# A change to a kernel

A Trainium2 kernel in raw Bass. Each change is traced through the code before it is run; then its result is given, and at the end why.

## The inputs

From the reference program:

~~~python
D_MODEL = 1024
BATCH = 1
SEQ = 1024
DEPTH = 1
N_META = 16
CHUNK = 128
HGRN_HEADS = 4
HGRN_HEAD_DIM = 128
HGRN_WIDTH = HGRN_HEADS * HGRN_HEAD_DIM
CONV_GROUPS = 4
CONV_WIDTH_CH = 512
CONV_K = 3
MIX_WIDTH = HGRN_WIDTH + CONV_WIDTH_CH
IN_PROJ_WIDTH = 4 * HGRN_WIDTH + 3 * CONV_WIDTH_CH
N_EXPERTS = 64
TOP_K = 8
EXPERT_FF = 256
SHARED_FF = 256
ROUTED_SCALE = 2.5
EXPERT_BLOCK = 128
EPS = 1e-6
kernel_name = 'hymba_hgrn2_shortconv_moe'
_drawn_inputs = setup_inputs
def setup_inputs(seed: int = 0) -> dict:
    key = jax.random.key(seed)
    ks = jax.random.split(key, 20)
    nrm = jax.random.normal
    return {
        'x': nrm(ks[0], (BATCH, SEQ, D_MODEL), jnp.float32),
        'meta_tokens': nrm(ks[1], (N_META, D_MODEL), jnp.float32),
        'norm_mix_g': 1.0 + 0.02 * nrm(ks[2], (DEPTH, D_MODEL), jnp.float32),
        'w_in': nrm(ks[3], (DEPTH, D_MODEL, IN_PROJ_WIDTH), jnp.float32) * D_MODEL ** -0.5,
        'lb_table': 0.5 * nrm(ks[4], (DEPTH + 1, HGRN_WIDTH), jnp.float32),
        'hgrn_norm_g': 1.0 + 0.02 * nrm(ks[5], (DEPTH, HGRN_WIDTH), jnp.float32),
        'conv_w': nrm(ks[6], (DEPTH, CONV_K, CONV_WIDTH_CH), jnp.float32) * CONV_K ** -0.5,
        'conv_norm_g': 1.0 + 0.02 * nrm(ks[7], (DEPTH, CONV_WIDTH_CH), jnp.float32),
        'w_out': nrm(ks[8], (DEPTH, MIX_WIDTH, D_MODEL), jnp.float32) * MIX_WIDTH ** -0.5,
        'norm_ffn_g': 1.0 + 0.02 * nrm(ks[9], (DEPTH, D_MODEL), jnp.float32),
        'w_router': nrm(ks[10], (DEPTH, D_MODEL, N_EXPERTS), jnp.float32) * D_MODEL ** -0.5,
        'router_bias': 0.01 * nrm(ks[11], (DEPTH, N_EXPERTS), jnp.float32),
        'w_gate_e': nrm(ks[12], (DEPTH, N_EXPERTS, D_MODEL, EXPERT_FF), jnp.float32) * D_MODEL ** -0.5,
        'w_up_e': nrm(ks[13], (DEPTH, N_EXPERTS, D_MODEL, EXPERT_FF), jnp.float32) * D_MODEL ** -0.5,
        'w_down_e': nrm(ks[14], (DEPTH, N_EXPERTS, EXPERT_FF, D_MODEL), jnp.float32) * EXPERT_FF ** -0.5,
        'w_gate_s': nrm(ks[15], (DEPTH, D_MODEL, SHARED_FF), jnp.float32) * D_MODEL ** -0.5,
        'w_up_s': nrm(ks[16], (DEPTH, D_MODEL, SHARED_FF), jnp.float32) * D_MODEL ** -0.5,
        'w_down_s': nrm(ks[17], (DEPTH, SHARED_FF, D_MODEL), jnp.float32) * SHARED_FF ** -0.5,
        'norm_final_g': 1.0 + 0.02 * nrm(ks[18], (D_MODEL,), jnp.float32),
    }
def setup_inputs(seed=0):
    import zlib
    import numpy as np
    out = dict(_drawn_inputs(seed))
    spreads = {}
    factors = {}
    for name, (base, spread) in spreads.items():
        noise = np.random.default_rng([zlib.crc32(name.encode()), seed]).standard_normal(out[name].shape)
        drawn = base * np.exp(spread * noise) if base else spread * noise
        out[name] = __import__('jax').numpy.asarray(drawn.astype(out[name].dtype))
    for name, factor in factors.items():
        out[name] = (out[name] * factor).astype(out[name].dtype)
    return out
~~~

## The kernel

This version passes the check below. Parts that the changes do not touch are left out, as marked.

~~~python
import itertools
import concourse.bass as bass
from concourse import mybir
from contextlib import ExitStack
F32 = mybir.dt.float32
F32R = mybir.dt.float32r
I32 = mybir.dt.int32
ALU = mybir.AluOpType
ACT = mybir.ActivationFunctionType
P = 128
D = 1024
KT = D // P
T = 1024
TT = T // P
META = 16
ALL = META + T
HEADS = 4
HW = HEADS * P
E_N = 64
TOPK = 8
FF = 256
EPS = 1e-6
LEVELS = [64, 32, 16, 8, 4, 2, 1]
CAP = 160
CAP1 = CAP - P
# ... lines 26 to 32 stand in the diff
ROUTED_SCALE = 2.5
COL_Q, COL_F, COL_I, COL_GB, COL_CV = 0, HW, 2 * HW, 3 * HW, 5 * HW
# ... lines 35 to 37 left out
        self.engine, self.sem, self.base, self.k = engine, sem, 0, 0
# ... lines 39 to 44 left out
        self.steps, self.base, self.k = steps, i * steps + self.start, 0
    def leave(self, turns):
        assert self.k == self.steps, (self.k, self.steps)
        self.base, self.k = self.start + turns * self.steps, 0
def bcast(ap, n):
    return ap.rearrange("p (a o) -> p a o", o=1).to_broadcast([ap.shape[0], ap.shape[1], n])
def shared(nc, tensors):
    with ExitStack() as ctx:
        return [ctx.enter_context(nc.sbuf_tensor(name, shape, F32R)) for name, shape in tensors]
def setup(nc, ctx, ins, K):
    def sb(name, shape, dt=F32):
# ... lines 56 to 76 stand in the diff
    w_in = ins["w_in"].rearrange("l (p t) n -> p (l t) n", t=KT)
    x = ins["x"].rearrange("b (j p) n -> p (b j) n", p=P)
    def keep(name, shape, dt=F32):
        return ctx_out.enter_context(nc.sbuf_tensor(name, shape, dt))
    (WI0,) = shared(nc, (("wi_high", [P, KT, HW]),))
    K.G = keep("G", [P, HEADS, T])
    (WI1,) = shared(nc, (("wi_low", [P, KT, HW]),))
    K.QO = keep("QO", [P, HEADS, T])
    K.V = K.place[:, 0:HEADS * ALL].rearrange("p (c t) -> p c t", t=ALL)
    K.ng = keep("ng", [P, 2, HEADS])
    with ExitStack() as ctx:
        def sb(name, shape, dt=F32):
            return ctx.enter_context(nc.sbuf_tensor(name, shape, dt))
        def ps(name, shape):
            return ctx.enter_context(nc.psum_tensor(name, shape, F32))
        sem = lambda n: ctx.enter_context(nc.semaphore(n))
# ... lines 93 to 113 left out
        WS = [[chunk(m[:, k, :]) for k in two] for two, m in (((2, 3), K.WF), ((0, 1), K.WQ))]
        WC = [[chunk(m[:, k, :]) for k in range(2)] for m in (K.WF, WLO)]
# ... lines 116 to 122 stand in the diff
        names = ("Z", "EZ", "SG", "KK", "BB", "QS", "QE", "DK", "KE", "KTS", "VC", "ST", "SCT")
        used = (HEADS + 1) * ALL + T
        placed = (6 * KT * FF - used) // HW
# ... lines 126 to 130 left out
        rest = K.place[:, used + placed * HW:]
# ... lines 132 to 134 left out
        Z, EZ, SG, KK, BB, QS, QE, DK, KE, KTS, VC, ST, SCT = (tile(k, n) for k, n in enumerate(names))
# ... lines 136 to 140 left out
        bank = [ps(f"bank{i}", [P, 512]) for i in range(2)]
# ... lines 142 to 149 left out
        s_xs, s_tr = sem("x_scaled"), sem("x_transposed")
# ... lines 151 to 163 left out
        blank, fill = xs[0], xs[1][:, 0:2 * CAP].rearrange("p (c w) -> p c w", w=2)
# ... lines 165 to 180 left out
        AHEAD = (2 * KT, 3 * KT // 2)
# ... lines 182 to 191 left out
        def _(sp):
# ... lines 193 to 199 left out
            for k in range(2):
                sp.dma_start(K.wi[:, 4 * k:4 * k + 4, :], w_in[:, 4 * k:4 * k + 4, COL_I:COL_I + HW]).then_inc(s_wi[k], 16)
# ... lines 202 to 227 left out
        def _(pool):
# ... lines 229 to 253 left out
            for l, half in enumerate(LEVELS):
                n = 64 // half
                m = masks[:, l, :].rearrange("p (h b r) -> p h b r", h=HEADS, r=half)
                pool.affine_select(out=m, in_=m, compare_op=ALU.is_ge, fill=0.0, base=0,
                                   pattern=[[0, HEADS], [-2 * half, n], [0, half]], channel_multiplier=1).then_inc(s_cst0, 1)
                pool.wait_ge(s_cst0, 3 + l)
                pool.affine_select(out=m, in_=m, compare_op=ALU.is_ge, fill=0.0, base=half - 1,
                                   pattern=[[0, HEADS], [2 * half, n], [0, half]], channel_multiplier=-1).then_inc(s_cst, 1)
# ... lines 262 to 310 left out
        def _(pe):
# ... lines 312 to 315 left out
            def turned(c):
                n = rows_of(c)
                pe.wait_ge(s_xs, c + 1)
                if c >= 2:
                    pe.wait_ge(s_ev, c - 1)
                rows = xs[c % 2][0:n, :].rearrange("p (k t) -> p t k", t=KT)
                for t in range(KT):
                    last = pe.transpose(pt[2 * (c % 2) + t // 4][:, t % 4, 0:n], rows[:, t, :], K.ident[0:n, 0:n])
                last.then_inc(s_tr, 1)
            def values(j):
# ... lines 326 to 328 left out
                for t in range(KT):
                    if j == 0 and t % 2 == 0:
                        pe.wait_ge(s_wsl, t // 2 + 1)
                    if j == TT:
                        out, rows = bank[j % 2][0:META, :], [m[:, t, 0:META] for m in (K.XH, K.XL)]
                    else:
                        out, rows = bank[j % 2][:, :], [m[:, t, META + j * P:META + j * P + P] for m in (K.XH, K.XL)]
# ... lines 336 to 381 left out
            def turn(hh, r, ahead):
                i = hh * 2 + r
                NS = len(LEVELS) + 1
                def level(l):
# ... lines 386 to 391 left out
                    else:
# ... lines 393 to 395 left out
                        W = WW[l % 2]
                        for h in range(HEADS):
                            late = W[:, h, :].rearrange("p (b z r) -> p b z r", z=2, r=half)[:, :, 1, :]
# ... lines 399 to 643 left out
        def _(dve):
            step = Chain(dve, s_d)
            tt, ts, stt = nc.vector.tensor_tensor, nc.vector.tensor_scalar, nc.vector.scalar_tensor_tensor
# ... lines 647 to 718 left out
            def gate(n):
# ... lines 720 to 760 left out
            def turn(i, ahead):
# ... lines 762 to 775 left out
                def keep_scores(l):
# ... lines 777 to 779 left out
                    _, late = halves(SCT[:, :, :], half)
# ... lines 781 to 830 left out
def phase_out_route(nc, ins, K, xn2_d, acc_d, tbl_d):
# ... lines 832 to 834 left out
    with ExitStack() as ctx:
        def sb(name, shape, dt=F32):
            return ctx.enter_context(nc.sbuf_tensor(name, shape, dt))
        def ps(name, shape):
            return ctx.enter_context(nc.psum_tensor(name, shape, F32))
        sem = lambda n: ctx.enter_context(nc.semaphore(n))
        wo = sb("wo", [P, KT, D])
        wds = K.SW[:, 4 * D:6 * D].rearrange("p (f n) -> p f n", f=2)
        gffn = K.SW[:, 6 * D:7 * D]
        H = [K.SW[:, 7 * D:8 * D], sb("H1", [P, D])[:, :]] + K.slot
        NH = len(H)
# ... lines 846 to 848 left out
        X2 = [work[:, (2 + i) * D:(3 + i) * D] for i in range(2)]
# ... lines 850 to 852 left out
        tail = K.place[:, 2 * HEADS * ALL + 3 * D:]
        wr = tail[:, 0:KT * E_N].rearrange("p (t n) -> p t n", t=KT)
        bias = tail[:, KT * E_N:(KT + 1) * E_N]
        sh = sb("sh", [P, 2 * TT])
        SC, BI, RE, MK, MS, GT, SL = (sb(n, [P, E_N]) for n in ("SC", "BI", "RE", "MK", "MS", "GT", "SL"))
        T1, trash = (K.SW[:, 8 * D + k * E_N:8 * D + (k + 1) * E_N] for k in range(2))
        e0 = sb("e0", [P, E_N])
        m8, s8 = sb("m8", [P, TOPK]), sb("s8", [P, TOPK])
# ... lines 861 to 880 stand in the diff
        gub = ps("gub", [P, 4, P])
        sm = ps("sm", [P, 4 * E_N])
        s_w, s_ws = sem("router_in"), sem("shared_in")
        s_wo, s_c = [sem(f"wo_in{i}") for i in range(2)], sem("gffn_in")
        s_h = [sem(f"h_in{i}") for i in range(NH)]
        s_k0, s_k = sem("patterns_cleared"), sem("patterns_set")
        s_sig, s_ag, s_ix = sem("sigmoids"), sem("slots_written"), sem("indices_ready")
        s_sq, s_ms, s_rt = sem("squares"), sem("mean_squares"), sem("roots")
        s_y, s_op, s_h2 = sem("mixed"), sem("out_projected"), sem("residual_added")
        s_s2, s_r2, s_x2 = sem("squares_summed2"), sem("root2"), sem("xn2_ready")
        s_t2, s_e2 = sem("xn2_turned"), sem("xn2_kept")
        s_xw = [sem(f"xn2_written{i}") for i in range(2)]
        s_lg, s_sc, s_mk, s_ga, s_rk, s_sl = (sem(n) for n in ("logits", "scores_r", "chosen", "gates_r", "ranks", "ranks_read"))
        s_pay, s_sca, s_ti = sem("payload"), sem("table_scattered"), sem("table_in")
        s_gu, s_sg, s_hs, s_yd, s_a = (sem(n) for n in ("shared_gate_up", "sig_shared", "hidden_shared", "shared_out", "acc_tile"))
        s_ao = K.s_ao
        s_all, s_ct, s_row, s_er = sem("all_chosen"), sem("counted"), sem("item_rows"), sem("experts_row")
        s_tx, s_tp, s_pre = sem("rest_repeated"), sem("table_turned"), sem("first_weights_in")
        s_d = sem("dve_steps2")
        block = ctx.enter_context(nc.Block())
# ... lines 901 to 907 stand in the diff
        K.rows_kept = 16 * (TT - len(SLOT_TILES))
        def gu_of(j):
            return ms[0] if j == TT - 2 else gub
# ... lines 911 to 913 left out
        def _(sp):
            for k in range(2):
                sp.dma_start(wo[:, :, 512 * k:512 * k + 512], w_out[:, :, 512 * k:512 * k + 512]).then_inc(s_wo[k], 16)
            sp.dma_start(H[0], x[:, 0, :]).then_inc(s_h[0], 16)
            sp.dma_start(gffn[:, :], ins["norm_ffn_g"].to_broadcast([P, D])).then_inc(s_c, 16)
            sp.dma_start(wr, ins["w_router"].rearrange("l (p t) n -> p (l t) n", t=KT)).then_inc(s_w, 16)
            sp.dma_start(bias, ins["router_bias"].to_broadcast([P, E_N])).then_inc(s_w, 16)
            for j in range(1, NH):
                sp.dma_start(H[j], x[:, j, :]).then_inc(s_h[j], 16)
# ... lines 923 to 925 left out
            def write_acc(j):
                sp.wait_ge(s_a, j + 1)
                sp.dma_start(accv[:, j, :], H[j % NH]).then_inc(s_ag if j in SLOT_TILES else s_ao, 16)
            for j in range(TT):
                if j >= 5:
                    write_acc(j - 5)
                    if j - 5 + NH < TT:
                        sp.wait_ge(s_ao, 16 * (j - 4))
                        sp.dma_start(H[j - 5], x[:, j - 5 + NH, :]).then_inc(s_h[j - 5], 16)
                sp.wait_ge(s_x2, j + 1)
                sp.dma_start(xn2v[:, j, :], X2[j % 2]).then_inc(s_xw[j % 2], 16)
# ... lines 937 to 945 left out
            sp.wait_ge(s_pre, 16 * 5)
# ... lines 947 to 953 stand in the diff
            pool.iota(pidx[:, :], [[0, 1]], base=-E_N, channel_multiplier=1, allow_small_or_imprecise_dtypes=True).then_inc(s_k, 1)
# ... lines 955 to 968 stand in the diff
                    pool.indirect_dma_start(tbl_d, bass.IndirectOffsetOnAxis(ap=si[:, j * TOPK + k:j * TOPK + k + 1], axis=0),
# ... lines 970 to 972 left out
            pool.indirect_dma_start(tbl.rearrange("i c w -> i (c w)"), None, tbl_rows,
# ... lines 974 to 983 stand in the diff
            done = {"turn": 0, "down": 0}
# ... lines 985 to 992 left out
            def project(j, half, part):
# ... lines 994 to 999 left out
                rows = slice(j * P, j * P + P)
# ... lines 1001 to 1006 left out
            def turn(j):
                pe.wait_ge(s_x2, j + 1)
                if j:
# ... lines 1010 to 1016 stand in the diff
                done["turn"] += 1
# ... lines 1018 to 1026 left out
            def ranks(j):
                if j == 0:
                    pe.wait_ge(s_k, N_SET)
# ... lines 1030 to 1033 left out
                last.then_inc(s_rk, 1)
            def hidden_free(j):
                if j == 0:
                    pe.wait_ge(s_ws, 48)
                else:
                    pe.wait_ge(s_hs, j if gu_of(j) is gub and gu_of(j - 1) is gub else j - 1)
# ... lines 1040 to 1043 left out
            def hidden_part(j, part):
# ... lines 1045 to 1048 left out
                if part == 3:
                    last.then_inc(s_gu, 1)
# ... lines 1051 to 1092 left out
            pe.matmul(sm[:, 2 * E_N:3 * E_N], K.ones[:, :], MS[:, :], start=True, stop=True).then_inc(s_ct, 1)
# ... lines 1094 to 1096 left out
            pe.matmul(op[0][0:1, 0:ITEMS], exf[0:ITEMS, :], K.ident[0:ITEMS, 0:ITEMS], start=True, stop=True).then_inc(s_er, 1)
            hidden_free(TT - 1)
# ... lines 1099 to 1112 stand in the diff
            down(TT - 1)
        @block.scalar
        def _(act):
# ... lines 1116 to 1126 left out
            def keep(j):
                act.wait_ge(s_t2, j + 1)
                for k in range(2):
                    last = act.copy(K.xT[:, 4 * k:4 * k + 4, j * P:j * P + P], td[k][:, :, :])
                last.then_inc(s_e2, 1)
            def row_squares(j):
# ... lines 1133 to 1135 left out
                act.activation(junk, H[j % NH], ACT.Square, accum_out=sh[:, j:j + 1]).then_inc(s_s2, 1)
                act.wait_ge(s_s2, j + 1)
                act.activation(sh[:, TT + j:TT + j + 1], sh[:, j:j + 1], ACT.Sqrt, bias=K.eps[:, 0:1], scale=1.0 / D).then_inc(s_r2, 1)
            def score(j):
# ... lines 1140 to 1142 left out
                act.activation(SC[:, :], sm[:, 0:E_N], ACT.Sigmoid).then_inc(s_sc, 1)
            def shared_sigmoid(j):
                act.wait_ge(s_gu, j + 1)
                if j:
                    act.wait_ge(s_hs, j)
                act.activation(sgs[:, :, :], gu_of(j)[:, 0:2, :], ACT.Sigmoid).then_inc(s_sg, 1)
# ... lines 1149 to 1176 left out
        def _(dve):
            step = Chain(dve, s_d)
            tt, ts, stt = nc.vector.tensor_tensor, nc.vector.tensor_scalar, nc.vector.scalar_tensor_tensor
            def mix(j):
# ... lines 1181 to 1193 left out
                tt(K.QO[:, :, cols], K.QO[:, :, cols], G[:, :, cols], ALU.mult).then_inc(s_y, 1)
            def residual(j):
                dve.wait_ge(s_h[j % NH], 16 * (j // NH + 1))
                for half in range(2):
                    dve.wait_ge(s_op, 2 * j + half + 1)
                    cols = slice(512 * half, 512 * half + 512)
                    tt(H[j % NH][:, cols], H[j % NH][:, cols], op[half][:, :], ALU.add).then_inc(s_h2, 1)
            def normed(j):
                if j == 0:
                    dve.wait_ge(s_c, 16)
                dve.wait_ge(s_r2, j + 1)
                step(nc.vector.reciprocal(sh[:, TT + j:TT + j + 1], sh[:, TT + j:TT + j + 1]))
# ... lines 1206 to 1214 stand in the diff
                    dve.wait_ge(s_k, N_SET)
                    step(nc.vector.memset(lowi[E_N:, :], 0.0))
                    step(ts(rowc[E_N:, :], pidx[E_N:, :], 1.0, None, ALU.add))
# ... lines 1218 to 1227 left out
            def place(j):
                dve.wait_ge(s_rk, j + 1)
# ... lines 1230 to 1244 left out
            def shared_hidden(j):
# ... lines 1246 to 1250 left out
                tt(hs_of(j)[:, :, :], sgs[:, :, :], gu[:, 2:4, :], ALU.mult).then_inc(s_hs, 1)
            def accumulate(j):
                for half in range(2):
                    dve.wait_ge(s_yd, 2 * j + half + 1)
                    cols = slice(512 * half, 512 * half + 512)
                    last = tt(H[j % NH][:, cols], H[j % NH][:, cols], td[half][:, :, :].rearrange("p a n -> p (a n)"), ALU.add)
                last.then_inc(s_a, 1)
# ... lines 1258 to 1265 stand in the diff
                if j >= LAG + 1:
                    shared_hidden(j - LAG - 1)
# ... lines 1268 to 1291 left out
            step(ts(rowi[:, :], rw[0:ITEMS, :], float(TABLE_ROWS - 1), None, ALU.min))
            step(ts(exf, tex, float(E_N - 1), lowi[:, 0:1], ALU.min, ALU.add))
            dve.sem_inc(s_row, 1)
# ... lines 1295 to 1303 stand in the diff
            accumulate(TT - 3)
# ... lines 1305 to 1323 stand in the diff
def expert_weights(ins):
    return (ins["w_gate_e"].rearrange("l e (p t) f -> p (l e) t f", t=KT),
            ins["w_up_e"].rearrange("l e (p t) f -> p (l e) t f", t=KT),
            ins["w_down_e"].rearrange("l e (f p) n -> p (l e) f n", p=P))
def phase_experts(nc, ins, K, xn2_d, acc_d, out):
    weights = expert_weights(ins)
    WR = K.WR
    with ExitStack() as ctx:
        def sb(name, shape, dt=F32):
            return ctx.enter_context(nc.sbuf_tensor(name, shape, dt))
        def ps(name, shape):
            return ctx.enter_context(nc.psum_tensor(name, shape, F32))
        sem = lambda n: ctx.enter_context(nc.semaphore(n))
# ... lines 1337 to 1343 stand in the diff
        HH = [sb(f"hidh{i}", [P, 2, P], F32R) for i in two]
# ... lines 1345 to 1368 stand in the diff
        A = [sb(f"A{j}", [P, D]) for j in range(TT)]
        junk = [sb(f"junkf{i}", [P, D]) for i in two]
        ss, rt = sb("ssf", [P, TT]), sb("rtf", [P, TT])
        gf = sb("gf", [P, D])
        s_a = [sem(f"acc_in{j}") for j in range(4)]
# ... lines 1374 to 1382 stand in the diff
        def _(sp):
            def load(n, q, matrices):
                e = sp.value_load(K.expert[0:1, bass.ds(n, 1)], min_val=0, max_val=E_N - 1)
                for k in matrices:
# ... lines 1387 to 1389 left out
                        sp.sem_inc(turn["sp"], 1)
                        sp.wait_ge(s_yr, n - 1)
                        sp.sem_inc(turn["sp"], 1)
                    elif k == 0:
                        sp.wait_ge(s_gu, n * 2 - 2)
                        sp.sem_inc(turn["sp"], 1)
# ... lines 1396 to 1403 left out
            sp.dma_start(gf[:, :], ins["norm_final_g"].rearrange("(o n) -> o n", o=1).to_broadcast([P, D])).then_inc(s_gf, 16)
# ... lines 1405 to 1411 left out
            sp.sem_inc(turn["sp"], 1)
# ... lines 1413 to 1418 left out
                sp.dma_start(outv[:, j, :], A[j][:, :]).then_inc(s_out, 16)
            sp.wait_ge(s_out, 16 * TT)
# ... lines 1421 to 1444 stand in the diff
                pool.wait_ge(s_si, n * 2 + 2)
                pool.sem_inc(turn["pool"], 1)
                pool.wait_ge(s_yk, n + 2)
                pool.sem_inc(turn["pool"], 1)
                pool.indirect_dma_start(acc_q, bass.IndirectOffsetOnAxis(ap=si[q][1][:, :], axis=0), YF[q][:, :], None,
                                        compute_op=ALU.add,
                                        bounds_check=QUARTERS * T - 1, oob_is_err=False).then_inc(s_ad, 16)
# ... lines 1452 to 1456 left out
            def turn_(i, q, ahead):
                n = i * 2 + q
# ... lines 1459 to 1488 stand in the diff
                turn_(0, q, 2)
            with pool.Fori(1, last) as i:
                for q in two:
                    turn_(i, q, 2)
            for q in two:
# ... lines 1494 to 1518 stand in the diff
                for k in two:
                    if f == 0:
# ... lines 1521 to 1528 stand in the diff
                pe.wait_ge(s_yk, n + 1)
                pe.wait_ge(s_dlo, n + 1)
# ... lines 1531 to 1537 left out
            def down(q, n, g):
# ... lines 1539 to 1541 left out
                for f in two:
                    hh, hl = HH[q][:, f, :], HL[q][:, f, :]
                    pe.matmul(yp[g][:, :], hh, high[:, f, cols], start=(f == 0), stop=False)
                    pe.matmul(yp[g][:, :], hh, low[:, f, cols], start=False, stop=False)
                    last = pe.matmul(yp[g][:, :], hl, high[:, f, cols], start=False, stop=(f == 1))
                last.then_inc(s_y, 1)
# ... lines 1548 to 1576 stand in the diff
                for q in two:
                    turn_(i, q, 2)
            turn_(last, 0, 2)
# ... lines 1580 to 1582 left out
        def _(act):
            act.sem_inc(s_ya, 2)
            act.sem_inc(s_yk, 1)
            def high_down(q, n, loads):
# ... lines 1587 to 1599 stand in the diff
            def evict_rest(q, n):
# ... lines 1601 to 1604 left out
            def evict(q, n, g):
                act.wait_ge(s_y, n * 2 + (g + 4))
                act.activation(YE[q][:, 512 * g:512 * g + 512], yp[g][:, :], ACT.Copy, scale=gt[q][0][:, 0:1]).then_inc(s_ya, 1)
            def turn_(i, q, ahead):
                n = i * 2 + q
                if ahead >= 1:
                    high_down(q, n, i + 1)
# ... lines 1612 to 1635 stand in the diff
                for q in two:
                    turn_(i, q, 2)
            turn_(last, 0, 2)
# ... lines 1639 to 1641 left out
            for j in range(TT):
# ... lines 1643 to 1649 left out
                act.activation(rt[:, j:j + 1], ss[:, j:j + 1], ACT.Sqrt, bias=K.eps[:, 0:1], scale=1.0 / D).then_inc(s_r, 1)
        @block.vector
# ... lines 1652 to 1657 stand in the diff
            def hidden(f, q, n):
                dve.wait_ge(s_ss, n * 2 + f + 1)
                step(tt(SS[:, f, :], SS[:, f, :], gu[f][:, 0, :], ALU.mult))
                if f == 0:
                    dve.wait_ge(s_y, n * 2 + 1)
                step(tt(HF[q][:, f, :], SS[:, f, :], gu[f][:, 1, :], ALU.mult))
                dve.sem_inc(s_gk, 1)
                step(nc.vector.tensor_copy(HH[q][:, f, :], HF[q][:, f, 0:P]))
# ... lines 1666 to 1675 stand in the diff
            with dve.Fori(0, last) as i:
# ... lines 1677 to 1684 left out
            for j in range(TT):
# ... lines 1686 to 1688 left out
                nc.vector.scalar_tensor_tensor(A[j][:, :], A[j][:, :], rt[:, j:j + 1], gf[:, :], ALU.mult, ALU.mult).then_inc(s_o, 1)
def build(nc, ins, out):
    xn2_d = nc.dram_tensor("xn2_rows", (T + CAP, D), F32, kind="Internal").ap()
# ... lines 1692 to 1696 left out
    K = Kept()
    with ExitStack() as ctx:
        setup(nc, ctx, ins, K)
        with ExitStack() as wide:
            (K.XH,) = shared(nc, (("xT_high", [P, KT, ALL]),))
            K.xT = wide.enter_context(nc.sbuf_tensor("xT", [P, KT, ALL], F32))[:, :, 0:T]
            with ExitStack() as mix:
                (K.XL,) = shared(nc, (("xT_low", [P, KT, ALL]),))
                K.SW = mix.enter_context(nc.sbuf_tensor("SW", [P, KT * ALL], F32))
# ... lines 1706 to 1724 left out
~~~

## The check

Each version is built for the chip and then run in the instruction-level simulator with its race detector on. The run must end, and the outputs must be finite and agree with the reference within bounds. A version can fail by a data race, a semaphore race, a deadlock, NaN or inf, wrong values, a read of memory that it has not written, or a refusal by the build. The simulator fills memory that was never written with NaN and refuses most reads of bytes that still belong to an earlier tile. The race detector takes semaphore waits and drains, with what follows from them, as order. Queue order serves between TensorE's matmuls and transposes, except in the row-tile case below; on another engine it does not order a compute instruction's write after an earlier compute instruction's read, whatever the distance. It also counts as data races, when nothing orders them, two engines on one PSUM bank and 32-partition quadrant, reads included; two matmuls from different row tiles of one tiling mode into one bank and quadrant; and two Pool instructions in which different Q7 cores both read or both write the same 16 partitions, the cores being counted from each operand's start partition. A wait on an engine's compute instruction covers its earlier compute instructions. Most reads of SBUF or PSUM bytes last written under another tensor's name are refused, padding included.

## Change 1, to the kernel above

~~~diff
--- before.py
+++ after.py
@@ -26,7 +26,7 @@
 QUARTERS = P // CAP1
 DQ = D // QUARTERS
 ITEMS = E_N + (T * TOPK) // CAP + 3
-PAIRS = ITEMS // 2
+RUNS = CAP // CAP1
 MORE = -(-T // CAP) - 1
 CHUNKS = MORE + 1
 TABLE_ROWS = E_N * CHUNKS + 1
@@ -56,21 +56,21 @@
         return ctx.enter_context(nc.sbuf_tensor(name, shape, dt))
     K.ident = sb("ident", [P, P])
     K.ones = sb("ones", [P, P])
-    K.tab = sb("tables", [P, 4 * ITEMS + PAIRS])
-    K.idx = [K.tab[:, k * ITEMS:(k + 1) * ITEMS].bitcast(I32) for k in range(2)]
-    K.gate = [K.tab[:, (2 + k) * ITEMS:(3 + k) * ITEMS] for k in range(2)]
-    K.rest = K.tab[:, 4 * ITEMS:4 * ITEMS + PAIRS].bitcast(I32)
+    K.tab = sb("tables", [P, max((3 + RUNS) * ITEMS, 2 * HW)])
+    K.idx = K.tab[:, 0:ITEMS].bitcast(I32)
+    K.gate = [K.tab[:, (1 + k) * ITEMS:(2 + k) * ITEMS] for k in range(2)]
+    K.quart = K.tab[:, 3 * ITEMS:(3 + RUNS) * ITEMS].bitcast(I32)
     K.expert = sb("expert", [1, ITEMS], I32)
     K.pairs = sb("pairs", [1, 1], I32)
     K.eps = sb("eps", [P, 1])
     (K.WF,) = shared(nc, (("wf_parts", [P, 4, D]),))
     K.wi = sb("wi", [P, KT, HW])
     slots = K.wi[:, :, :].rearrange("p t n -> p (t n)")
+    K.XQ = [slots[:, i * RUNS * DQ:(i + 1) * RUNS * DQ] for i in range(2)]
     K.slot = [slots[:, i * D:i * D + D] for i in range(4)]
     (K.WQ,) = shared(nc, (("wq_parts", [P, 6, D]),))
     K.place = sb("place", [P, 2 * 3 * KT * FF])
     K.s_g = [ctx.enter_context(nc.semaphore(f"gathered{i}")) for i in range(2)]
-    K.s_gr = ctx.enter_context(nc.semaphore("rest_gathered"))
     K.s_ao = ctx.enter_context(nc.semaphore("acc_written"))
     K.WR = [[K.place[:, (3 * i + k) * KT * FF:(3 * i + k + 1) * KT * FF] for k in range(3)] for i in range(2)]
 def phase_front(nc, ctx_out, ins, K, parts_d, xn2_d, acc_d, tbl_d):
@@ -116,7 +116,7 @@
         raws = [K.place[:, (2 + i) * D:(3 + i) * D] for i in range(2)]
         duo = [K.WQ[:, 4:6, :], XP[:, :, :]]
         masks = sb("masks", [P, len(LEVELS), HEADS * 64], mybir.dt.int16)
-        restart = sb("restart", [P, HEADS, P])
+        restart = K.tab[:, HW:2 * HW].rearrange("p (h t) -> p h t", h=HEADS)
         cw = sb("cw", [P, 3, HEADS])
         C = K.place[:, HEADS * ALL:(HEADS + 1) * ALL]
         B = K.place[:, (HEADS + 1) * ALL:(HEADS + 1) * ALL + T]
@@ -861,20 +861,18 @@
         gs = sb("gs", [P, 1])
         si = sb("si", [P, TT * TOPK], I32)
         pay = sb("pay", [P, TT, TOPK, 2])
-        before = sb("before", [P, P])
-        sgs, hs = sb("sgs", [P, 2, P]), sb("hs", [P, 2, P])
-        pairsel = sb("pairsel", [ITEMS, PAIRS])
-        par = sb("par", [ITEMS, 2])
-        quarter, side, lowi, rowc, pidx = (sb(n, [P, 1]) for n in ("quarter", "side", "lowi", "rowc", "pidx"))
+        before = K.place[:, 5 * KT * FF:5 * KT * FF + P]
+        sgs, hs = sb("sgs", [P, 2, P]), tail[:, KT * E_N + 128:KT * E_N + 128 + 2 * P].rearrange("p (f t) -> p f t", f=2)
+        quarter, lowi, rowc, pidx = (sb(n, [P, 1]) for n in ("quarter", "lowi", "rowc", "pidx"))
         rowi = sb("rowi", [ITEMS, 1], I32)
         twos = tail[0:1, (KT + 1) * E_N:(KT + 1) * E_N + 32]
         late = wo[:, 0:2, :].rearrange("p c n -> p (c n)")
         tbl = late[0:ITEMS, 0:2 * CAP].rearrange("i (c w) -> i c w", w=2)
-        tbx = late[0:ITEMS, 320:320 + 2 * P].rearrange("i (k a c) -> i k a c", k=2, c=CAP1)
-        tbq = late[0:ITEMS, 640:640 + 4 * CAP1].rearrange("i (h q c) -> i h q c", h=2, q=2)
-        cnt, ext, inc, le, zero = (late[:, 768 + k * E_N:768 + (k + 1) * E_N] for k in range(5))
-        tex, base, rw, exf = (late[:, 1152 + 16 * k:1152 + 16 * k + 1] for k in range(4))
-        pr, tj = late[0:1, 1216:1217], late[0:1, 1232:1264]
+        tbx = late[0:ITEMS, 320:320 + RUNS * P].rearrange("i (s a c) -> i s a c", s=RUNS, c=CAP1)
+        tgx = late[0:ITEMS, 320 + RUNS * P:320 + (RUNS + 1) * P].rearrange("i (a c) -> i a c", c=CAP1)
+        cnt, ext, inc, le, zero = (late[:, 1152 + k * E_N:1152 + (k + 1) * E_N] for k in range(5))
+        tex, base, rw, exf = (late[:, 1536 + 16 * k:1536 + 16 * k + 1] for k in range(4))
+        pr, tj = late[0:1, 1600:1601], late[0:1, 1616:1648]
         ms = [ps(f"ms{i}", [P, HEADS, P]) for i in range(2)]
         op = [ps(f"op{k}", [P, 512]) for k in range(2)]
         td = [ps(f"td{i}", [P, 4, P]) for i in range(2)]
@@ -901,7 +899,7 @@
         xn2v = xn2_d[0:T, :].rearrange("(j p) n -> p j n", p=P)
         accv = acc_d[0:T, :].rearrange("(j p) n -> p j n", p=P)
         tbl_rows = tbl_d.rearrange("(i c) w -> i (c w)", c=CAP)
-        N_SET = 6
+        N_SET = 5
         LAG = 3
         SLOT_TILES = (2, 3, 4)
         SOON = (2, 3)
@@ -947,7 +945,6 @@
         @block.gpsimd
         def _(pool):
             pool.memset(before[:, :], 1.0).then_inc(s_k0, 1)
-            pool.memset(pairsel[:, :], 1.0).then_inc(s_k0, 1)
             pool.iota(lowi[:, :], [[0, 1]], base=0, channel_multiplier=1, allow_small_or_imprecise_dtypes=True).then_inc(s_k0, 1)
             pool.iota(rowc[:, :], [[0, 1]], base=0, channel_multiplier=CHUNKS, allow_small_or_imprecise_dtypes=True).then_inc(s_k0, 1)
             pool.iota(e0[:, :], [[CHUNKS * CAP, E_N]], base=1, channel_multiplier=0, allow_small_or_imprecise_dtypes=True).then_inc(s_k, 1)
@@ -955,14 +952,9 @@
             pool.iota(twos, [[2, 32]], base=1, channel_multiplier=0, allow_small_or_imprecise_dtypes=True).then_inc(s_k, 1)
             pool.iota(pay[:, :, :, 0], [[P, TT], [0, TOPK]], base=0, channel_multiplier=1,
                       allow_small_or_imprecise_dtypes=True).then_inc(s_k, 1)
-            pool.wait_ge(s_k0, 4)
+            pool.wait_ge(s_k0, 3)
             pool.affine_select(out=before[:, :], in_=before[:, :], compare_op=ALU.is_gt, fill=0.0,
                                base=0, pattern=[[1, P]], channel_multiplier=-1).then_inc(s_k, 1)
-            pool.affine_select(out=pairsel[:, :], in_=pairsel[:, :], compare_op=ALU.is_ge, fill=0.0,
-                               base=0, pattern=[[-2, PAIRS]], channel_multiplier=1).then_inc(s_k0, 1)
-            pool.wait_ge(s_k0, 5)
-            pool.affine_select(out=pairsel[:, :], in_=pairsel[:, :], compare_op=ALU.is_ge, fill=0.0,
-                               base=1, pattern=[[2, PAIRS]], channel_multiplier=-1).then_inc(s_k, 1)
             for j in range(TT):
                 for k in range(TOPK):
                     pool.wait_ge(s_pay, j * TOPK + k + 1)
@@ -974,10 +966,10 @@
                                     bass.IndirectOffsetOnAxis(ap=rowi[:, :], axis=0)).then_inc(s_ti, 16)
             pool.wait_ge(s_ag, 16 * len(SLOT_TILES))
             pool.wait_ge(s_ix, 1)
-            pool.indirect_dma_start(K.slot[0], None, xn2_d, bass.IndirectOffsetOnAxis(ap=K.idx[0][:, 0:1], axis=0)) \
-                .then_inc(K.s_g[0], 16)
-            pool.indirect_dma_start(K.slot[2][:, 0:D // 2], None, xn2_d.rearrange("r (h n) -> (r h) n", h=2), bass.IndirectOffsetOnAxis(ap=K.rest[:, 0:1], axis=0)) \
-                .then_inc(K.s_gr, 16)
+            quarters_d = xn2_d.rearrange("r (b n) -> (r b) n", b=QUARTERS)
+            for s in range(RUNS):
+                pool.indirect_dma_start(K.XQ[0][:, s * DQ:(s + 1) * DQ], None, quarters_d,
+                                        bass.IndirectOffsetOnAxis(ap=K.quart[:, s:s + 1], axis=0)).then_inc(K.s_g[0], 16)
             pool.wait_ge(s_ti, 16)
         @block.tensor
         def _(pe):
@@ -1010,7 +1002,7 @@
                     pe.wait_ge(s_e2, j)
                 if done["down"]:
                     pe.wait_ge(s_a, done["down"])
-                rows = X2[j % 2].rearrange("p (t k) -> p t k", t=KT)
+                rows = X2[j % 2].rearrange("p (k t) -> p t k", t=KT)
                 for t in range(KT):
                     last = pe.transpose(td[t // 4][:, t % 4, :], rows[:, t, :], K.ident[:, :])
                 last.then_inc(s_t2, 1)
@@ -1099,14 +1091,16 @@
             hidden_part(TT - 1, 0)
             hidden_part(TT - 1, 1)
             pe.wait_ge(s_ti, 16)
+            pe.wait_ge(s_tx, 1)
+            for s in range(RUNS):
+                out = ms[1][:, s, 0:ITEMS] if s < RUNS - 1 else op[0][:, 0:ITEMS]
+                last = pe.transpose(out, tbx[:, s, :, :].rearrange("i a c -> i (a c)"), K.ident[0:ITEMS, 0:ITEMS])
+            last.then_inc(s_tp, 1)
             for k in range(2):
                 pe.transpose(op[1][:, k * ITEMS:(k + 1) * ITEMS], tbl[:, 0:P, k], K.ident[0:ITEMS, 0:ITEMS])
-            pe.wait_ge(s_tx, 4)
-            for k in range(2):
-                pe.transpose(op[1][:, 2 * P + k * ITEMS:2 * P + (k + 1) * ITEMS], tbx[:, k, :, :].rearrange("i a c -> i (a c)"),
-                             K.ident[0:ITEMS, 0:ITEMS])
-            pe.matmul(ms[1][:, 0, 0:PAIRS], tbq[:, :, :, :].rearrange("i h q c -> i (h q c)"), pairsel[:, :],
-                      start=True, stop=True).then_inc(s_tp, 1)
+            pe.wait_ge(s_tx, 2)
+            pe.transpose(op[1][:, 2 * ITEMS:3 * ITEMS], tgx[:, :, :].rearrange("i a c -> i (a c)"),
+                         K.ident[0:ITEMS, 0:ITEMS]).then_inc(s_tp, 1)
             hidden_part(TT - 1, 2)
             hidden_part(TT - 1, 3)
             down(TT - 2)
@@ -1206,9 +1200,7 @@
                 if j >= 2:
                     dve.wait_ge(s_t2, j - 1)
                     dve.wait_ge(s_xw[j % 2], 16 * (j // 2))
-                by_k = [a.rearrange("p (k t) -> p k t", t=KT) for a in (H[j % NH], gffn[:, :])]
-                stt(X2[j % 2].rearrange("p (t k) -> p k t", t=KT), by_k[0], sh[:, TT + j:TT + j + 1], by_k[1], ALU.mult, ALU.mult) \
-                    .then_inc(s_x2, 1)
+                stt(X2[j % 2], H[j % NH], sh[:, TT + j:TT + j + 1], gffn[:, :], ALU.mult, ALU.mult).then_inc(s_x2, 1)
             def choose(j):
                 if j == 0:
                     dve.wait_ge(s_w, 32)
@@ -1258,8 +1250,6 @@
             mix(0)
             for j in range(QUARTERS):
                 step(nc.vector.memset(quarter[j * CAP1:(j + 1) * CAP1, :], float(j)))
-            for h in range(2):
-                step(nc.vector.memset(side[h * 2 * CAP1:(h + 1) * 2 * CAP1, :], float(h)))
             for j in range(TT):
                 if j + 1 < TT:
                     mix(j + 1)
@@ -1295,9 +1285,6 @@
             step(ts(tj, twos, inc[0:1, E_N - 1:E_N], None, ALU.is_lt))
             step(nc.vector.reduce_sum(pr, tj, mybir.AxisListType.X))
             step(ts(K.pairs[:, :], pr, float(E_N // 2 - 1), None, ALU.add))
-            for q in range(2):
-                step(nc.vector.reduce_sum(par[:, q:q + 1], K.ident[0:ITEMS, :].rearrange("p (m q) -> p q m", q=2)[:, q, :],
-                                          mybir.AxisListType.X))
             shared_hidden(TT - 3)
             accumulate(TT - 4)
             shared_hidden(TT - 2)
@@ -1305,19 +1292,19 @@
             dve.wait_ge(s_er, 1)
             step(nc.vector.tensor_copy(K.expert[:, :], op[0][0:1, 0:ITEMS]))
             dve.wait_ge(s_ti, 16)
+            nc.vector.tensor_copy(tbx[:, :, :, :], tbl[:, :, 0].rearrange("i (s o c) -> i s o c", s=RUNS, o=1)
+                                  .to_broadcast([ITEMS, RUNS, QUARTERS, CAP1])).then_inc(s_tx, 1)
+            nc.vector.tensor_copy(tgx[:, :, :], tbl[:, P:CAP, 1].rearrange("i (o c) -> i o c", o=1)
+                                  .to_broadcast([ITEMS, QUARTERS, CAP1])).then_inc(s_tx, 1)
+            dve.wait_ge(s_tp, 1)
+            by_run = K.quart.rearrange("p (n s) -> p s n", s=RUNS)
+            ts(by_run[:, 0:RUNS - 1, :], ms[1][:, :, 0:ITEMS], float(QUARTERS), quarter[:, 0:1], ALU.mult, ALU.add)
+            step(ts(by_run[:, RUNS - 1, :], op[0][:, 0:ITEMS], float(QUARTERS), quarter[:, 0:1], ALU.mult, ALU.add))
+            dve.sem_inc(s_ix, 1)
+            dve.wait_ge(s_tp, 2)
+            nc.vector.tensor_copy(K.idx, op[1][:, 0:ITEMS])
             for k in range(2):
-                nc.vector.tensor_copy(tbx[:, k, :, :], tbl[:, P:CAP, k].rearrange("i (o c) -> i o c", o=1)
-                                      .to_broadcast([ITEMS, QUARTERS, CAP1])).then_inc(s_tx, 1)
-            for q in range(2):
-                ts(tbq[:, :, q, :], tbl[:, P:CAP, 0].rearrange("i (o c) -> i o c", o=1).to_broadcast([ITEMS, 2, CAP1]),
-                   par[:, q:q + 1], None, ALU.mult).then_inc(s_tx, 1)
-            dve.wait_ge(s_tp, 1)
-            nc.vector.tensor_copy(K.idx[0], op[1][:, 0:ITEMS])
-            nc.vector.tensor_copy(K.gate[0], op[1][:, ITEMS:2 * ITEMS])
-            ts(K.rest, ms[1][:, 0, 0:PAIRS], 2.0, side[:, 0:1], ALU.mult, ALU.add)
-            ts(K.idx[1], op[1][:, 2 * P:2 * P + ITEMS], float(QUARTERS), quarter[:, 0:1], ALU.mult, ALU.add)
-            step(nc.vector.tensor_copy(K.gate[1], op[1][:, 2 * P + ITEMS:2 * P + 2 * ITEMS]))
-            dve.sem_inc(s_ix, 1)
+                nc.vector.tensor_copy(K.gate[k], op[1][:, (1 + k) * ITEMS:(2 + k) * ITEMS])
             shared_hidden(TT - 1)
             accumulate(TT - 2)
             accumulate(TT - 1)
@@ -1337,7 +1324,7 @@
         two = range(2)
         WH = [sb(f"WH{i}", [P, KT * FF], F32R) for i in two]
         WL = [sb(f"WL{i}", [P, KT * FF], F32R) for i in two]
-        XG, XR = K.slot[0:2], K.slot[2][:, 0:D // 2]
+        XQ = K.XQ
         XS = sb("XS", [P, 2, KT, CAP])
         SS = sb("SS", [P, 2, CAP])
         HF = [sb(f"HF{i}", [P, 2, CAP]) for i in two]
@@ -1345,24 +1332,20 @@
         HL = [sb(f"hidr{i}", [P, 2, P], F32R) for i in two]
         YE = [sb(f"YE{i}", [P, D]) for i in two]
         YF = [sb(f"YF{i}", [P, DQ]) for i in two]
-        gi = [sb(f"gi{i}", [P, 1], I32) for i in two]
-        gj = sb("gj", [P, 1], I32)
+        gi = [sb(f"gi{i}", [P, RUNS], I32) for i in two]
         si = [(sb(f"sia{i}", [P, 1], I32), sb(f"sib{i}", [P, 1], I32)) for i in two]
         gt = [(sb(f"gta{i}", [P, 1]), sb(f"gtb{i}", [P, 1])) for i in two]
-        halves_d = xn2_d.rearrange("r (h n) -> (r h) n", h=2)
+        quarters_d = xn2_d.rearrange("r (b n) -> (r b) n", b=QUARTERS)
         acc_q = acc_d.rearrange("r (j n) -> (r j) n", j=QUARTERS)
         gu = [ps(f"gu{f}", [P, 2, CAP]) for f in two]
-        xp = [ps(f"xp{i}", [P, 4, P]) for i in two]
         yp = [ps(f"ype{h}", [P, 512]) for h in two]
         yr = ps("yrest", [P, DQ])
-        yp0 = yp[0][:, :].rearrange("p (t s) -> p t s", t=4)
         s_raw = [[sem(f"weights_in{i}{k}") for k in range(3)] for i in two]
         s_dhi, s_dlo = sem("down_high"), sem("down_low")
-        s_gi, s_gj, s_si = sem("gather_index"), sem("rest_index"), sem("scatter_index")
-        s_g, s_gr = K.s_g, K.s_gr
+        s_gi, s_si = sem("gather_index"), sem("scatter_index")
+        s_g = K.s_g
         s_gt, s_ad, s_free = sem("gates_set"), sem("rows_added"), sem("rows_free")
-        s_tm, s_xk = sem("x_turned"), sem("x_kept")
-        s_tr, s_rk = sem("rest_turned"), sem("rest_kept")
+        s_xk = sem("x_turned")
         s_gu, s_gk = sem("gate_up_done"), sem("gate_up_used")
         s_ss, s_he, s_hc = sem("sig_e"), sem("hidden_e"), sem("hidden_steps")
         s_y, s_ya, s_yr, s_yk = sem("y_done"), sem("y_kept"), sem("rest_done"), sem("rest_stored")
@@ -1374,9 +1357,10 @@
         s_gf, s_s, s_r, s_rc, s_o, s_out = sem("gfinal_in"), sem("squares_f"), sem("roots_f"), sem("recips_f"), sem("rows_f"), sem("out_written")
         accv = acc_d[0:T, :].rearrange("(j p) n -> p j n", p=P)
         outv = out.rearrange("b (j p) n -> p (b j) n", p=P)
-        turn = {e: sem(f"turn_{e}") for e in ("sp", "pool")}
+        turn = {e: sem(f"turn_{e}") for e in ("sp", "pool", "dve")}
         block = ctx.enter_context(nc.Block())
         LIMIT = ITEMS // 2 - 1
+        LANDED = 16 * RUNS
         def pairs(engine):
             return engine.value_load(K.pairs[0:1, 0:1], min_val=E_N // 2 - 1, max_val=LIMIT - 1)
         @block.sync
@@ -1421,24 +1405,21 @@
         @block.gpsimd
         def _(pool):
             def gather(q, n):
-                pool.tensor_copy(gi[q][:, :], K.idx[0][:, bass.ds(n, 1)]).then_inc(s_gi, 1)
+                pool.tensor_copy(gi[q][:, :], K.quart[:, bass.ds(n * RUNS, RUNS)]).then_inc(s_gi, 1)
                 pool.wait_ge(s_gi, n - 1)
                 pool.sem_inc(turn["pool"], 1)
-                pool.indirect_dma_start(XG[q][:, :], None, xn2_d, bass.IndirectOffsetOnAxis(ap=gi[q][:, :], axis=0)) \
-                    .then_inc(s_g[q], 16)
-            def gather_rest(m):
-                pool.tensor_copy(gj[:, :], K.rest[:, bass.ds(m, 1)]).then_inc(s_gj, 1)
-                pool.wait_ge(s_gj, m)
-                pool.sem_inc(turn["pool"], 1)
-                pool.indirect_dma_start(XR, None, halves_d, bass.IndirectOffsetOnAxis(ap=gj[:, :], axis=0)) \
-                    .then_inc(s_gr, 16)
+                gather_runs(q, [gi[q][:, s:s + 1] for s in range(RUNS)])
+            def gather_runs(q, index):
+                for s in range(RUNS):
+                    pool.indirect_dma_start(XQ[q][:, s * DQ:(s + 1) * DQ], None, quarters_d,
+                                            bass.IndirectOffsetOnAxis(ap=index[s], axis=0)).then_inc(s_g[q], 16)
             def gates(n, q):
                 for r in two:
                     last = pool.tensor_copy(gt[q][r][:, :], K.gate[r][:, bass.ds(n, 1)])
                 last.then_inc(s_gt, 1)
             def add_rows(n, q):
-                for r in two:
-                    pool.tensor_copy(si[q][r][:, :], K.idx[r][:, bass.ds(n, 1)]).then_inc(s_si, 1)
+                pool.tensor_copy(si[q][0][:, :], K.idx[:, bass.ds(n, 1)]).then_inc(s_si, 1)
+                pool.tensor_copy(si[q][1][:, :], K.quart[:, bass.ds(n * RUNS + (RUNS - 1), 1)]).then_inc(s_si, 1)
                 if not isinstance(n, int) or n > 0:
                     pool.wait_ge(s_ad, n * 32)
                     pool.sem_inc(s_free, 1)
@@ -1459,30 +1440,19 @@
                 if ahead >= 1:
                     gates(n + 1, 1 - q)
                 if ahead >= 2:
-                    pool.wait_ge(s_g[q], i * 16 + 32)
+                    pool.wait_ge(s_g[q], i * LANDED + 2 * LANDED)
                     pool.sem_inc(turn["pool"], 1)
-                    pool.wait_ge(s_tm, n * 2 + 6)
+                    pool.wait_ge(s_xk, n + 3)
                     pool.sem_inc(turn["pool"], 1)
                     gather(q, n + 4)
-                    if q == 0:
-                        pool.wait_ge(s_gr, i * 16 + 32)
-                        pool.sem_inc(turn["pool"], 1)
-                        pool.wait_ge(s_tr, i + 2)
-                        pool.sem_inc(turn["pool"], 1)
-                        gather_rest(i + 2)
                 add_rows(n, q)
             pool.sem_inc(s_free, 2)
-            pool.indirect_dma_start(XG[1][:, :], None, xn2_d, bass.IndirectOffsetOnAxis(ap=K.idx[0][:, 1:2], axis=0)).then_inc(s_g[1], 16)
+            gather_runs(1, [K.quart[:, RUNS + s:RUNS + s + 1] for s in range(RUNS)])
             gates(0, 0)
-            pool.wait_ge(s_g[0], 16)
-            pool.wait_ge(s_tm, 2)
-            gather(0, 2)
-            pool.wait_ge(s_gr, 16)
-            pool.wait_ge(s_tr, 1)
-            gather_rest(1)
-            pool.wait_ge(s_g[1], 16)
-            pool.wait_ge(s_tm, 4)
-            gather(1, 3)
+            for q in two:
+                pool.wait_ge(s_g[q], LANDED)
+                pool.wait_ge(s_xk, q + 1)
+                gather(q, 2 + q)
             pool.wait_ge(K.s_ao, K.rows_kept)
             last = pairs(pool)
             for q in two:
@@ -1494,25 +1464,13 @@
                 turn_(last, q, 1)
             turn_(last + 1, 0, 0)
             for q in two:
-                pool.wait_ge(s_g[q], last * 16 + 32)
+                pool.wait_ge(s_g[q], last * LANDED + 2 * LANDED)
                 pool.sem_inc(turn["pool"], 1)
-            pool.wait_ge(s_gr, last * 16 + 32)
-            pool.sem_inc(turn["pool"], 1)
             pool.wait_ge(s_ad, last * 64 + 96)
             pool.sem_inc(turn["pool"], 1)
         @block.tensor
         def _(pe):
             pe.sem_inc(s_y, 3)
-            def turned(q):
-                rows = XG[q][:, :].rearrange("p (t k) -> p t k", t=KT)
-                for t in range(KT):
-                    last = pe.transpose(xp[t // 4][:, t % 4, :], rows[:, t, :], K.ident[:, :])
-                    if t % 4 == 3:
-                        last.then_inc(s_tm, 1)
-            def rest_turned(bank):
-                for t in range(KT // 2):
-                    last = pe.transpose(bank[:, t, :], XR[:, t * P:t * P + P], K.ident[:, :])
-                last.then_inc(s_tr, 1)
             def gate_up(q, n, f, loads):
                 if n is not None:
                     pe.wait_ge(s_gk, n * 2 + (f - 1))
@@ -1521,8 +1479,6 @@
                         pe.wait_ge(s_raw[q][k], loads * 16)
                     raw = WR[q][k][:, :].rearrange("p (t f) -> p t f", t=KT)
                     for t in range(KT):
-                        if n is None and f == 0 and k == 0 and t % 4 == 0:
-                            pe.wait_ge(s_xk, t // 4 + 1)
                         last = pe.matmul(gu[f][:, k, :], raw[:, t, f * P:f * P + P], XS[:, q, t, :], start=(t == 0), stop=(t == KT - 1))
                 last.then_inc(s_gu, 1)
             def down_rest(q, n):
@@ -1548,29 +1504,14 @@
             def turn_(i, q, ahead):
                 n = i * 2 + q
                 if ahead >= 1:
-                    pe.wait_ge(s_xk, n * 2 + 4)
-                    pe.wait_ge(s_rk, i * 2 + (2 * q + 2))
+                    pe.wait_ge(s_xk, n + 2)
                     gate_up(1 - q, n + 1, 0, i + (q + 1))
-                if ahead >= 2:
-                    pe.wait_ge(s_g[q], i * 16 + 32)
-                    turned(q)
-                if ahead >= 1:
                     gate_up(1 - q, n + 1, 1, None)
-                if ahead >= 2 and q == 0:
-                    pe.wait_ge(s_gr, i * 16 + 32)
-                    pe.wait_ge(s_xk, n * 2 + 6)
-                    rest_turned(xp[0])
                 down_rest(q, n)
                 for g in two:
                     down(q, n, g)
-            pe.wait_ge(s_gr, 16)
-            rest_turned(yp0)
-            pe.wait_ge(s_g[0], 16)
-            turned(0)
-            pe.wait_ge(s_rk, 2)
+            pe.wait_ge(s_xk, 1)
             gate_up(0, None, 0, 1)
-            pe.wait_ge(s_g[1], 16)
-            turned(1)
             gate_up(0, None, 1, None)
             last = pairs(pe)
             with pe.Fori(0, last) as i:
@@ -1587,13 +1528,6 @@
                 act.wait_ge(s_y, n * 2 + 1)
                 act.wait_ge(s_raw[q][2], loads * 16)
                 act.activation(WH[q][:, :], WR[q][2][:, :], ACT.Copy).then_inc(s_dhi, 1)
-            def keep(h, q, n):
-                act.wait_ge(s_tm, n * 2 + (h + 1))
-                act.copy(XS[:, q, 4 * h:4 * h + 4, 0:P], xp[h][:, :, :]).then_inc(s_xk, 1)
-            def keep_rest(h, m, bank):
-                act.wait_ge(s_tr, m + 1)
-                act.copy(XS[:, :, 4 * h:4 * h + 4, P:CAP],
-                         bank[:, :, 2 * CAP1 * h:2 * CAP1 * (h + 1)].rearrange("p t (q s) -> p q t s", q=2)).then_inc(s_rk, 1)
             def sigmoid(f, n):
                 act.wait_ge(s_gu, n * 2 + (f + 1))
                 act.activation(SS[:, f, :], gu[f][:, 0, :], ACT.Sigmoid).then_inc(s_ss, 1)
@@ -1612,24 +1546,12 @@
                     sigmoid(0, n + 1)
                 if ahead == 1:
                     high_down(1 - q, n + 1, i + 2)
-                if ahead >= 2:
-                    keep(0, q, n + 2)
-                    keep(1, q, n + 2)
                 if ahead >= 1:
                     sigmoid(1, n + 1)
-                if ahead >= 2 and q == 0:
-                    keep_rest(0, i + 1, xp[0])
-                    keep_rest(1, i + 1, xp[0])
                 evict_rest(q, n)
                 for g in two:
                     evict(q, n, g)
-            keep_rest(0, 0, yp0)
-            keep_rest(1, 0, yp0)
-            keep(0, 0, 0)
-            keep(1, 0, 0)
             sigmoid(0, 0)
-            keep(0, 1, 1)
-            keep(1, 1, 1)
             sigmoid(1, 0)
             last = pairs(act)
             with act.Fori(0, last) as i:
@@ -1652,6 +1574,13 @@
         def _(dve):
             step = Chain(dve, s_hc)
             tt = nc.vector.tensor_tensor
+            def turned(q, n, landed):
+                if n is not None:
+                    dve.wait_ge(s_gu, n * 2 - 2)
+                dve.wait_ge(s_g[q], landed)
+                dve.sem_inc(turn["dve"], 1)
+                nc.vector.transpose(XS[:, q, :, :].rearrange("p t (s j) -> p s t j", s=RUNS),
+                                    XQ[q].rearrange("p (s i t) -> p s t i", s=RUNS, t=KT)).then_inc(s_xk, 1)
             def low_down(q, n):
                 dve.wait_ge(s_dhi, n + 1)
                 tt(WL[q][:, :], WR[q][2][:, :], WH[q][:, :].bitcast(F32), ALU.subtract).then_inc(s_dlo, 1)
@@ -1666,10 +1595,14 @@
                 tt(HL[q][:, f, :], HF[q][:, f, 0:P], HH[q][:, f, :].bitcast(F32), ALU.subtract).then_inc(s_he, 1)
             def turn_(i, q, ahead):
                 n, o = i * 2 + q, 1 - q
+                if ahead >= 2:
+                    turned(q, n + 2, i * LANDED + 2 * LANDED)
                 low_down(q, n)
                 if ahead >= 1:
                     hidden(0, o, n + 1)
                     hidden(1, o, n + 1)
+            for q in two:
+                turned(q, None, LANDED)
             hidden(0, 0, 0)
             hidden(1, 0, 0)
             last = pairs(dve)
~~~

### Trace

1. Hunks in order.
- `PAIRS` becomes `RUNS` = 160//32 = 5. ITEMS = 64+51+3 = 118, QUARTERS = 4, DQ = 256.
- `K.tab` has max(944, 1024) = 1024 columns: idx 0:118, gates 118:354, `K.quart` 354:944. `K.XQ` is `wi` 0:1280 and 1280:2560. `s_gr` goes.
- `restart` moves to `K.tab[:, 512:1024]`.
- `before` moves to `K.place` 10240:10368, `hs` to `tail` 640:896; `tbx`, `tgx` and the counters are re-laid in `late`.
- `N_SET` 6 to 5; `pairsel` goes; `s_k0` wait 4 to 3.
- Five first gathers into `K.XQ[0]` on `s_g[0]`.
- `turn` reads X2 as "(k t)"; `normed` writes X2 unpermuted.
- PE table transposes into `ms[1]`, `op[0]`, `op[1]`; new `s_tx`, `s_tp` counts.
- `side`, `par` go; DVE fills `tbx`, `tgx`, `quart`, raises `s_ix` earlier.
- Experts: `XQ`, `gi` [P,5], `xp`, `s_tm`, `s_tr`, `s_rk` go; `LANDED` = 80.
- Pool gathers five runs and waits on `s_xk`.
- PE and ACT transposes and keeps go; DVE `turned` uses `nc.vector.transpose`.

2. Layouts. `late` has 2048 columns: `tbl` 0:320, `tbx` 320:960, `tgx` 960:1088, counters 1152:1472, scalars 1536 to 1584, `tj` to 1648. These are disjoint.
`tail` starts at 8·1040+3072 = 11392 and has 12288−11392 = 896 columns: `wr` 0:512, `bias` 512:576, `twos` 576:608, `hs` 640:896, an exact fit.
`restart` and `quart` share the name "tables" in different phases.
`before` lies below 11392. The range of `work` (lines 846 to 848) is left out; X2 uses its columns 2D:4D, and no printed line places it on 10240:10368.

3. Do the early weight loads (`s_pre`, 5 DMAs) hit `before` or `hs`? `WR[1][2]` is 10240:12288, which already held `wr` and `bias`. Five of six matrices are counted, and both new views sit in the sixth region. The load lines 937 to 945 are left out.

4. `s_k` increments: e0, pidx, twos, pay, the `before` select, five in all, equal to `N_SET`. `s_k0`: memset, lowi, rowc, three, met by `pool.wait_ge(s_k0, 3)`.

5. PSUM in the table step. `op[1]` takes 3·118 = 354 ≤ 512 columns. `ms[1][:, s, 0:118]` for s = 0..3 fits one bank; the Trainium skill (PSUM — Partial Sum Buffer) states that several transposes packed in one bank are fine since nothing accumulates.
Does the s = 4 transpose overwrite `op[0]` before `K.expert` is copied? DVE steps that copy, then issues the `tbx` copy raising `s_tx` to 1; `pe.wait_ge(s_tx, 1)` covers the earlier DVE instruction.
After `s_tp` ≥ 1 DVE reads `ms[1]` and `op[0]` while PE writes `op[1]`, `gub`, `td`: different banks. `op[1]` is read after `dve.wait_ge(s_tp, 2)`. PE's `tgx` read waits `s_tx` ≥ 2. `hs_of` and `down` are left out.

6. `s_ix` now rises before `K.idx` and `K.gate` are written. The gathers behind it read only `K.quart`, covered by the stepped `ts`. `idx` and `gate` are read in the experts block; later DVE instructions (`accumulate`, `s_a`) follow them in this block. The printed readers are ordered by the block change that also orders `K.expert`.

7. First gathers write `wi` 0:1280, which is slot 0 and a quarter of slot 1, that is H[2] and H[3]. NH = 6; tiles 6 and 7 use H[0], H[1]. `pool.wait_ge(s_ag, 16 * len(SLOT_TILES))` = 48 covers the stores of tiles 2, 3, 4. `XQ[1]` spans slots 1 and 2, H[3] and H[4], and is written in the next block. No conflict.

8. Values. Partition p = 32a+c of `quart` for item n, run s holds 4·token(32s+c)+a. So `XQ[p, s·256+m]` = x[token, 256a+m], with m = 8i+t. The Trainium skill (VectorE: DVE Perf Modes) states that the DVE transposes 32×32 blocks only. Each (s, t) block of quadrant a gives out[32a+i, s, t, c] = x[token(32s+c), 8(32a+i)+t]. The weights are "(p t)" with d = 8p+t, which matches, and xn2 rows are now natural. `turn` with "(k t)" gives partition k = d//8, matching `w_router`. The rest scatter uses `quart[n·5+4]` = 4·token(128+c)+a, the old `idx[1]`. `tgx` reproduces the old `gate[1]`. Both operands are SBUF, start at partition 0, three free dims, 1280 elements each with inner run 32. The printed operands break no stated rule.

9. `s_xk` counts one per item: value m+1 after item m.
PE prologue waits 1 (item 0). Turn n waits n+2 for item n+1: n = 0 needs 2, given by the prologue.
DVE `turned(q, n+2)` waits `s_gu` ≥ 2n+2, item n's gate and up finished with `XS[:, q]`: n = 0 needs 2, from the PE prologue; n = 5 needs 12, from PE turn 4.
It waits `s_g[q]` ≥ 80i+160: at i = 0, item q (80) plus item 2+q (160).

10. Can different increments meet the `s_g` waits? Pool's `gather(q, n+4)` follows `s_xk` ≥ n+3, DVE's transpose of item n+2, which follows DVE's own wait. Pool also waits the same total itself. Waits fall only on full multiples of 80, so all five DMAs have landed; the read of `XQ[q]` ends before the overwrite. `gi[q]` is rewritten only after its gathers completed. `s_gi` ≥ n−1 for item n: item 2 gives 1, closing the copy-to-DMA order.

11. Deadlock. Turn 0: DVE needs `s_gu` 2 (PE prologue, `n is None`, no `s_gk` wait) and item 2's gather (needs `s_xk` 1). PE's `gate_up(1, 1, 0)` needs `s_gk` 1 from the prologue `hidden`. Turn n: item n+2's gather comes in Pool turn n−2, after `add_rows(n−3)`, which depends on earlier turns only. PE's `down_rest(n)` needs `low_down(n)`, behind a `turned` whose waits are already met.

12. Last trips. PE and ACT run `Fori(0, last)`, then `turn_(last, 0, 2)`; DVE's tail (1677 to 1684) is left out. Pool's last gathers come at i = last−1, giving `s_g` = 80·last+160, equal to its final wait. Pool waits `s_xk` up to 2·last+2, supplied within DVE's loop: 2 + 2·last. A tail `turn_(last, 0, 2)` would need `s_g[0]` ≥ 80·last+160, which is reached, as the old PE wait 16·last+32 was. The highest item is 2·last+3; with last ≤ 57 that is 117, and columns end at 590 = 5·118.

13. Removed waits. PE's prologue second `gate_up` reads item 0 only. ACT's sigmoids wait `s_gu`. `yp[0]` loses its use as a transpose bank, and PSUM use shrinks by two banks. SBUF: `tab` grows 493 columns; `restart` (512), `before`, `hs`, `pairsel` are released in their phases; experts grow about 2 KiB, a total that cannot be formed from printed lines.

14. Weighing. No printed line yields a fault. The riskiest new access is the DVE transpose overwriting `XS[:, q]` and reading `XQ[q]`, closed by `dve.wait_ge(s_gu, n * 2 - 2)`, `dve.wait_ge(s_g[q], landed)` and `pool.wait_ge(s_xk, n + 3)`. Residual risk lies in experts-phase space, the 4-D transpose operands and the `place` views. The forecast is a pass.

Verdict before the run: it passes the check (chance of passing: 66 in 100).

### Result

The version passed the check. It also gave the right result on a Trainium2 chip.

## Why change 1 passed

A near version failed with a data race:

~~~text
PsumBankConflict: PSUM bank conflict (core 0): DVE READ(op1) and the earlier PE WRITE(op1) both use PSUM bank 3, partitions 0-31, and nothing orders them: the earlier instruction is PE instruction #2681 and engine DVE is only synchronized with PE instructions through #2678.
Prior Instruction I-4529 :  PE Matmult wait:S[rest_repeated]>=2 out=[dt.float32@op1_set+236:[[512, 128], [1, 118]]] in=[dt.float32@ident_set:[[128, 118], [1, 118]], dt.float32@wo_set+960:[[8192, 118], [1, 128]]] start_tensor_calc=True stop_tensor_calc=True is_transpose=True tile_size=(128, 128) tile_position=(0, 0)  update:S[table_turned]++1
[cut]
~~~

From that version to this one:

~~~diff
--- before.py
+++ after.py
@@ -1094,5 +1094,5 @@
             pe.wait_ge(s_tx, 1)
             for s in range(RUNS):
-                out = ms[1][:, s, 0:ITEMS] if s < RUNS - 1 else op[1][:, 3 * ITEMS:4 * ITEMS]
+                out = ms[1][:, s, 0:ITEMS] if s < RUNS - 1 else op[0][:, 0:ITEMS]
                 last = pe.transpose(out, tbx[:, s, :, :].rearrange("i a c -> i (a c)"), K.ident[0:ITEMS, 0:ITEMS])
             last.then_inc(s_tp, 1)
@@ -1300,5 +1300,5 @@
             by_run = K.quart.rearrange("p (n s) -> p s n", s=RUNS)
             ts(by_run[:, 0:RUNS - 1, :], ms[1][:, :, 0:ITEMS], float(QUARTERS), quarter[:, 0:1], ALU.mult, ALU.add)
-            step(ts(by_run[:, RUNS - 1, :], op[1][:, 3 * ITEMS:4 * ITEMS], float(QUARTERS), quarter[:, 0:1], ALU.mult, ALU.add))
+            step(ts(by_run[:, RUNS - 1, :], op[0][:, 0:ITEMS], float(QUARTERS), quarter[:, 0:1], ALU.mult, ALU.add))
             dve.sem_inc(s_ix, 1)
             dve.wait_ge(s_tp, 2)
~~~

The easiest place to break was the PSUM staging of the table transposes. `ms[1]` holds four runs, so the fifth needs another bank. After `dve.wait_ge(s_tp, 1)` DVE reads all five runs while PE goes on writing `op[1]`.

The near version put the fifth run at `op[1][:, 3 * ITEMS:4 * ITEMS]`, columns 354:472. The write named in its message is the `tgx` transpose: input `wo_set+960`, output `op1_set+236` (2·118), wait `rest_repeated>=2`. DVE was synchronized only through #2678, and that write is #2681, which fits two `tbl` transposes and then `tgx`. The DVE read is the stepped `ts` into `by_run[:, RUNS - 1, :]`: in that version it is the only DVE read of `op[1]` between `dve.wait_ge(s_tp, 1)` and `dve.wait_ge(s_tp, 2)`.

The columns are disjoint, 236:354 against 354:472, but the rule goes by bank and quadrant. The message states it, and the Trainium skill (PSUM — Partial Sum Buffer) says two engines collide there even at different addresses. The near version on a chip: not run.

With `op[0][:, 0:ITEMS]` the early reads stay in `ms[1]` and `op[0]`, and `op[1]` is read only after `dve.wait_ge(s_tp, 2)`. Reusing `op[0]` is ordered too: DVE copies `K.expert` out of it before the `tbx` copy that meets `pe.wait_ge(s_tx, 1)`.

The trace in hindsight. Step 5 decided the case: it placed the reads after `s_tp` ≥ 1 in `ms[1]` and `op[0]`, apart from `op[1]`, and closed the reuse of `op[0]` with `pe.wait_ge(s_tx, 1)`. Step 14 ranked the DVE transpose as the riskiest access, while the near version broke at step 5's bank choice. Steps 2, 3, 5, 6 and 12 rested partly on left-out lines: the range of `work`, the early weight loads, `hs_of` and `down`, the ordering at the block change, and DVE's tail. Step 13 formed no space total. The passed check and the correct chip run settle the doubts about space, the transpose operands and the `place` views.

To carry over. When a change splits one PE completion signal into stages so that another engine can read PSUM early, list the banks read after each stage and check that PE writes none of them after that stage's signal with nothing to order the write and the read. Disjoint columns of one bank and quadrant do not separate two engines.
